# A change to a kernel

A Trainium2 kernel in Tile. Each change is traced through the code before it is run; then its result is given, and at the end why.

## The inputs

From the reference program:

~~~python
D_MODEL = 1024
BATCH = 1
SEQ = 512
DEPTH = 2
GRID_W = 64
CTX_LEN = 256
HEAD_DIM = 64
N_HEADS = D_MODEL // HEAD_DIM
HEADS_A = N_HEADS // 2
HEADS_B = N_HEADS - HEADS_A
GQA_GROUP = 4
KV_A = HEADS_A // GQA_GROUP
KV_B = HEADS_B // GQA_GROUP
WINDOW = 128
Q_BLOCK = 128
HEADS_C = D_MODEL // (2 * HEAD_DIM)
FFN_HIDDEN = ((8 * D_MODEL // 3 + 255) // 256) * 256
ROPE_THETA = 10000.0
EPS = 1e-6
NEG_INF = -1e30
N_EVEN = (DEPTH + 1) // 2
N_ODD = DEPTH // 2
EVEN_IN = (HEADS_A + 2 * KV_A + HEADS_B + 2 * KV_B) * HEAD_DIM
EVEN_OUT = (HEADS_A + HEADS_B) * HEAD_DIM
ODD_IN = 3 * 2 * HEADS_C * HEAD_DIM
ODD_OUT = HEADS_C * 2 * HEAD_DIM
kernel_name = "hybrid_dit_window_axial_diff_prefix"
_drawn_inputs = setup_inputs
def setup_inputs(seed: int = 0) -> dict:
    key = jax.random.key(seed)
    ks = jax.random.split(key, 26)
    f32 = jnp.float32
    def nrm(k, shape, s):
        return jax.random.normal(k, shape, f32) * s
    def gain(k, shape):
        return 1.0 + 0.02 * jax.random.normal(k, shape, f32)
    D, F, d = D_MODEL, FFN_HIDDEN, HEAD_DIM
    return {
        "x": nrm(ks[0], (BATCH, SEQ, D), 1.0),
        "c": nrm(ks[1], (BATCH, D), 1.0),
        "ctx": nrm(ks[2], (BATCH, CTX_LEN, D), 1.0),
        "c_ctx": nrm(ks[3], (D,), 1.0),
        "mod_w": nrm(ks[4], (DEPTH, D, 6 * D), 0.5 * D ** -0.5),
        "mod_b": nrm(ks[5], (DEPTH, 6 * D), 0.02),
        "norm_mix_w": gain(ks[6], (DEPTH, D)),
        "norm_ffn_w": gain(ks[7], (DEPTH, D)),
        "ev_w_in": nrm(ks[8], (N_EVEN, D, EVEN_IN), D ** -0.5),
        "ev_w_out": nrm(ks[9], (N_EVEN, EVEN_OUT, D), EVEN_OUT ** -0.5),
        "ev_qn_a": gain(ks[10], (N_EVEN, d)),
        "ev_kn_a": gain(ks[11], (N_EVEN, d)),
        "ev_qn_b": gain(ks[12], (N_EVEN, d)),
        "ev_kn_b": gain(ks[13], (N_EVEN, d)),
        "ev_sink_a": nrm(ks[14], (N_EVEN, HEADS_A), 0.5),
        "od_w_in": nrm(ks[15], (N_ODD, D, ODD_IN), D ** -0.5),
        "od_w_out": nrm(ks[16], (N_ODD, ODD_OUT, D), ODD_OUT ** -0.5),
        "od_qn": gain(ks[17], (N_ODD, d)),
        "od_kn": gain(ks[18], (N_ODD, d)),
        "od_lq1": nrm(ks[19], (N_ODD, d), 0.1),
        "od_lk1": nrm(ks[20], (N_ODD, d), 0.1),
        "od_lq2": nrm(ks[21], (N_ODD, d), 0.1),
        "od_lk2": nrm(ks[22], (N_ODD, d), 0.1),
        "od_subln": gain(ks[23], (N_ODD, 2 * d)),
        "ffn_w_in": nrm(ks[24], (DEPTH, D, 2 * F), D ** -0.5),
        "ffn_w_out": nrm(ks[25], (DEPTH, F, D), F ** -0.5),
    }
def setup_inputs(seed=0):
    import zlib
    import numpy as np
    out = dict(_drawn_inputs(seed))
    spreads = {}
    factors = {'norm_mix_w': 8.0,
     'norm_ffn_w': 6.625,
     'ev_qn_a': 8.0,
     'ev_kn_a': 8.0,
     'ev_qn_b': 8.0,
     'ev_kn_b': 8.0,
     'ev_sink_a': 8.0,
     'od_qn': 8.0,
     'od_kn': 8.0,
     'od_lq1': 8.0,
     'od_lk1': 8.0,
     'od_lq2': 37.516,
     'od_lk2': 8.0,
     'od_subln': 197.35}
    for name, (base, spread) in spreads.items():
        noise = np.random.default_rng([zlib.crc32(name.encode()), seed]).standard_normal(out[name].shape)
        drawn = base * np.exp(spread * noise) if base else spread * noise
        out[name] = __import__('jax').numpy.asarray(drawn.astype(out[name].dtype))
    for name, factor in factors.items():
        out[name] = (out[name] * factor).astype(out[name].dtype)
    return out
~~~

## The kernel

This version passes the check below. Parts that the changes do not touch are left out, as marked.

~~~python
import math
from contextlib import ExitStack, contextmanager
import numpy as np
import concourse.bass as bass
import concourse.tile as tile
from concourse import mybir
from concourse._compat import with_exitstack
F32 = mybir.dt.float32
F32R = mybir.dt.float32r
BF16 = mybir.dt.bfloat16
AF = mybir.ActivationFunctionType
ALU = mybir.AluOpType
AX = mybir.AxisListType
AP = bass.AP
P = 128
D = 1024
KT = D // P
SEQ = 512
CTX = 256
NT = (SEQ + CTX) // P
NTX = SEQ // P
TOK = SEQ + CTX
HD = 64
FFN = 2816
NF = FFN // P
EPS = 1e-6
NEG = -1e30
GRID_W = 64
THETA = 10000.0
CTX_FIRST = (4, 5, 0, 1, 2, 3)
WBUF = 5
PBUF = 4
MODS0 = (0, 2, 2, 0)
LAM_INIT = 0.8 - 0.6 * math.exp(-0.3)
C_ID, C_S2, C_ONE, C_S4 = 0, 128, 130, 258
C_N = C_S4 + 4
def swap_pairs(ap):
    dims = [list(d) for d in ap.ap]
    step, n = dims[-1]
    return AP(ap.tensor, ap.offset + step, dims[:-1] + [[2 * step, n // 2], [-step, 2]])
def bc(ap, pos, n):
    dims = [list(d) for d in ap.ap]
    return AP(ap.tensor, ap.offset, dims[:pos] + [[0, n]] + dims[pos:])
def dram_rows(ap, n=P):
    return AP(ap.tensor, ap.offset, [[0, n]] + [list(d) for d in ap.ap])
@with_exitstack
def backbone(es: ExitStack, tc: tile.TileContext, x, c, ctx, c_ctx, mod_w, mod_b, norm_mix_w, norm_ffn_w,
             ev_w_in, ev_w_out, ev_qn_a, ev_kn_a, ev_qn_b, ev_kn_b, ev_sink_a,
             od_w_in, od_w_out, od_qn, od_kn, od_lq1, od_lk1, od_lq2, od_lk2, od_subln,
             ffn_w_in, ffn_w_out, consts, masks, rope, out):
    nc = tc.nc
    PSUM = bass.MemoryType.PSUM
    cp = es.enter_context(tc.tile_pool(name="cp", bufs=1))
    keep = es.enter_context(tc.tile_pool(name="keep", bufs=1))
    small = es.enter_context(tc.tile_pool(name="small", bufs=6))
    dram = es.enter_context(tc.tile_pool(name="dram", bufs=1, space=bass.MemoryType.DRAM))
    p_1 = es.enter_context(tc.tile_pool(name="p_1", bufs=1, space=PSUM))
    p_sc = None
    turn = {"acc": 0, "tr": 0, "sum": 0}
    def phase_pool(name, side="left", **kw):
        return tc.tile_pool(name=name, bufs=1, side=side, reuse_waits="tile", **kw)
    class Pool:
        def __init__(self, name, side="left", **kw):
            self.cm = phase_pool(name, side, **kw)
            self.pool = self.cm.__enter__()
        def close(self):
            self.cm.__exit__(None, None, None)
    def raw_tile(shape, name):
        return keep.tile(shape, F32, name=name, tag="raw", bufs=2)
    def acc_tile(name, n=512, one=None):
        if one is None:
            one = turn["acc"] = 1 - turn["acc"]
        return p_1.tile([P, 512], F32, name=name, tag=f"acc{one}")[:, :n]
    def z_tile(name, shape):
        return acc_tile(name).rearrange("p (k c) -> p k c", c=P)
    def tr_tile(name, shape, dt=F32, one=None):
        if one is None:
            one = turn["tr"] = 1 - turn["tr"]
        return p_1.tile(shape, dt, name=name, tag=f"tr{one}")
    @contextmanager
    def behind(*names):
        with ExitStack() as st:
            for name in names:
                if name in turn:
                    st.enter_context(tc.issue_after(turn[name].ins))
            yield
# ... lines 87 to 129 left out
    def mod_steps(l, part, n, new_tile, pool, bank, wide=None, room=("modr", 1)):
# ... lines 131 to 135 left out
        for pc in range(pieces):
            w = new_tile([P, kp, width], "modw")
# ... lines 138 to 146 left out
        yield
# ... lines 148 to 153 left out
    def mod_chunk(*args, **kw):
        for _ in mod_steps(*args, **kw):
            pass
    def mod_stream(groups, pool, bank):
# ... lines 158 to 163 left out
        def load(g, c, pc):
# ... lines 165 to 168 left out
            raws.append((g, c, pc, w))
        def products(g, c, pc, w):
            streams = c[3]
            if not pc:
                accs[c] = [pool.tile([P, width], F32, name="ma", tag="ma", bufs=6) for _ in range(streams)]
# ... lines 174 to 191 left out
            if pc and c == g[-1]:
                full.append(g)
        def sums(g):
            every = [acc for c in g for acc in accs.pop(c)]
# ... lines 196 to 202 left out
            yield
# ... lines 204 to 211 left out
        while pieces or raws or full or rows:
            if rows:
                for _ in rows.pop():
                    pass
            if full:
                rows.append(sums(full.pop()))
                next(rows[0])
            if len(raws) == 2 or not pieces and raws:
                with behind("evac"):
                    products(*raws.pop(0))
            if pieces:
                load(*pieces.pop(0))
            yield
# ... lines 225 to 258 left out
    def norm_steps(t, xt, l, f, pool, tags=(("nh", 2), ("nhc", 2)), room=None, bank=tr_tile, to=None, pool_scale=False):
# ... lines 260 to 262 left out
        halves = hc if isinstance(hc, list) else [hc[:, 0:4], hc[:, 4:8]]
# ... lines 264 to 271 left out
        yield
# ... lines 273 to 287 left out
    def norm_hT(*args, **kw):
        with tc.high_priority(300):
            for _ in norm_steps(*args, **kw):
                pass
    def unit(pool, views, shape, bufs, name, sub=None, new_tile=raw_tile):
        raw = new_tile(shape, name + "r")
        for dst, src in views(raw):
            turn["load"] = nc.sync.dma_start(dst, src)
        p_hi, p_lo = pool if isinstance(pool, tuple) else (pool, pool)
        hi = p_hi.tile(shape, F32R, name=name + "h", tag="whi", bufs=bufs)
        lo = p_lo.tile(shape, F32R, name=name + "l", tag="wlo", bufs=bufs)
        with behind("pool_scale"):
            nc.scalar.copy(hi, raw)
            (sub or nc.vector).tensor_sub(lo, raw, f32(hi))
        return hi, lo
# ... lines 303 to 310 left out
        w = pool.tile([P, 2, HD], F32, name="rw", tag="rw")
# ... lines 312 to 324 left out
        nc.sync.dma_start(rp, rope)
        n = nq + nk
        w = pool.tile([P, 2, 2, HD], F32, name="rw", tag="rw")
        nc.sync.dma_start(w[:, 0, 0, :], dram_rows(wq))
        nc.sync.dma_start(w[:, 0, 1, :], dram_rows(wk))
        nc.vector.tensor_scalar(w[:, 0, 0, :], w[:, 0, 0, :], HD ** -0.5, None, ALU.mult)
        for j in range(2):
            nc.vector.tensor_copy(w[:, 1, j, :].rearrange("p (a b) -> p a b", b=2), swap_pairs(w[:, 0, j, :]))
        tb = pool.tile([P, NTX, 2, n, HD], F32, name="rt", tag="rt")
        wc = pool.tile([P, n, HD], F32, name="rc", tag="rc")
        for j, h0, m in ((0, 0, nq), (1, nq, nk)):
            nc.vector.tensor_copy(wc[:, h0:h0 + m], bc(w[:, 0, j, :], 1, m))
            for i in range(2):
                wj = bc(bc(w[:, i, j, :], 1, m), 1, NTX)
                nc.vector.tensor_tensor(tb[:, :, i, h0:h0 + m], bc(rp[:, :, i, :], 2, m), wj, ALU.mult)
        return wc, tb
    def rotate_all(raw, h0, n, t, wc, tb, pool):
        sq = pool.tile([P, n * HD], F32, name="sq", tag="qz", bufs=2)
        nc.scalar.activation(sq, raw, AF.Square)
        ss = small.tile([P, n], F32, name="qss", tag="qss")
        nc.vector.tensor_reduce(ss, sq.rearrange("p (h d) -> p h d", d=HD), AX.X, ALU.add)
        r = rsqrt(ss, n, 1.0 / HD, "q")
        y = pool.tile([P, n, HD], F32, name="qy", tag="qy", bufs=2)
        rh = raw.rearrange("p (h d) -> p h d", d=HD)
        if t >= NTX:
            nc.vector.tensor_tensor(y, rh, wc[:, h0:h0 + n], ALU.mult)
            return y, r
        z = pool.tile([P, n, HD], F32, name="qz", tag="qz", bufs=2)
        nc.vector.tensor_tensor(z.rearrange("p h (a b) -> p (h a) b", b=2),
                                swap_pairs(raw), tb[:, t, 1].rearrange("p h (a b) -> p (h a) b", b=2), ALU.mult)
        nc.vector.tensor_tensor(y, rh, tb[:, t, 0], ALU.mult)
        nc.vector.tensor_add(y, y, z)
        return y, r
    def rotate(raw, nq, nk, t, w, tb, pool):
        n = nq + nk
        sq = pool.tile([P, n * HD], F32, name="sq", tag="qz", bufs=2)
        nc.scalar.activation(sq, raw, AF.Square)
        ss = small.tile([P, n], F32, name="qss", tag="qss")
        nc.vector.tensor_reduce(ss, sq.rearrange("p (h d) -> p h d", d=HD), AX.X, ALU.add)
        r = rsqrt(ss, n, 1.0 / HD, "q")
        y = pool.tile([P, n, HD], F32, name="qy", tag="qy", bufs=2)
        rh = raw.rearrange("p (h d) -> p h d", d=HD)
        parts = [p for p in ((0, 0, nq), (1, nq, nk)) if p[2]]
        if t >= NTX:
            for j, h0, m in parts:
                nc.vector.tensor_tensor(y[:, h0:h0 + m], rh[:, h0:h0 + m], bc(w[:, j, :], 1, m), ALU.mult)
            return y, r
        z = pool.tile([P, n, HD], F32, name="qz", tag="qz", bufs=2)
        for j, h0, m in parts:
            sn = tb[:, j, t, 1, :].rearrange("p (a b) -> p a b", b=2)
            nc.vector.tensor_tensor(z[:, h0:h0 + m].rearrange("p h (a b) -> p h a b", b=2),
                                    swap_pairs(rh[:, h0:h0 + m]), bc(sn, 1, m), ALU.mult)
            nc.vector.tensor_tensor(y[:, h0:h0 + m], rh[:, h0:h0 + m], bc(tb[:, j, t, 0, :], 1, m), ALU.mult)
        nc.vector.tensor_add(y, y, z)
        return y, r
    def project(ps, t, ws, c0, c1, ks=range(KT)):
        hs = [tile_T(j, t) for j in range(2)]
        for k in ks:
            whi, wlo = ws[k // 2]
            a, b = whi[:, k % 2, c0:c1], wlo[:, k % 2, c0:c1]
            nc.tensor.matmul(ps, hs[0][:, k, :], a, start=k == 0, stop=False)
            nc.tensor.matmul(ps, hs[0][:, k, :], b, start=False, stop=False)
            nc.tensor.matmul(ps, hs[1][:, k, :], a, start=False, stop=k == KT - 1)
    def residual(xt, ps, g, n, pool=None, eng=nc.vector, rb=2):
        tmp = ps if pool is None else pool.tile([P, 512], F32, name="rtmp", tag="rtmp", bufs=rb)
        nc.vector.tensor_mul(tmp, ps, g[:, n * 512:(n + 1) * 512])
        eng.tensor_add(xt[:, n * 512:(n + 1) * 512], xt[:, n * 512:(n + 1) * 512], tmp)
    def split(pool, src, shape, tag, bufs):
        hi = pool.tile(shape, F32R, name=tag + "h", tag=tag + "h", bufs=bufs)
        lo = pool.tile(shape, F32R, name=tag + "l", tag=tag + "l", bufs=bufs)
        turn[tag] = nc.scalar.copy(hi, src), nc.vector.tensor_sub(lo, src, f32(hi))
        return hi, lo
# ... lines 397 to 413 stand in the diff
        qs = {}
        yield qs, kT, vv
        for t in CTX_FIRST:
            ps = acc_tile("inps", 384, one=0) if b or t in CTX_FIRST[-2:] else p_sc.pool.tile([P, 1024], F32, name="inps", tag="sc", bufs=2)[:, :384]
            project(ps, t, ws, 0, 384, range(4))
            yield
            project(ps, t, ws, 0, 384, range(4, KT))
            raw = wp.tile([P, 384], F32, name="qkv", tag="qkv", bufs=2)
            nc.scalar.copy(raw, ps)
            nc.gpsimd.tensor_copy(vv[:, t, :], raw[:, 320:384])
            y, r = rotate(raw[:, 0:320], 4, 1, t, wc, tb, wp)
            nc.gpsimd.tensor_tensor(y, y, bc(r, 2, HD), ALU.mult)
            qd = wp.tile([P, 4, 2, HD], F32R, name="qd", tag="qd", bufs=2)
            nc.scalar.copy(qd[:, :, 0, :], y[:, 0:4])
            nc.vector.tensor_sub(qd[:, :, 1, :], y[:, 0:4], f32(qd[:, :, 0, :]))
            kd = wp.tile([P, 2, 2, HD], F32R, name="kd", tag="kd", bufs=2)
            kb = bc(y[:, 4, :], 1, 2)
            nc.scalar.copy(kd[:, 0], kb)
            nc.gpsimd.tensor_sub(kd[:, 1], kb, f32(kd[:, 0]))
            def turn_q(t=t, qd=qd):
# ... lines 434 to 440 stand in the diff
                pk = tr_tile("kpt", [P, 2, P], F32R)
                for j in range(2):
                    nc.tensor.transpose(pk[:, j, :], kd[:, j].rearrange("p a d -> p (a d)"), identr)
                nc.scalar.copy(kT[:, :, t * P:(t + 1) * P], f32(pk))
            later += [turn_q, turn_k]
            yield
    def attend0(b, t, state, o_t, sink, negsink, mp):
        qs, kT, vv = state
        isA = b < 2
        if t >= NTX:
            xt0, nx = 0, 0
        elif isA:
            xt0 = max(t - 1, 0)
            nx = min(t + 2, NTX) - xt0
        else:
            xt0, nx = 0, NTX
        n = CTX + nx * P
        k0, k1 = xt0 * P, (xt0 + nx) * P
        vt = [4, 5] + list(range(xt0, xt0 + nx))
        masks = []
        if isA and nx and t > 0:
            masks.append((t - 1 - xt0, 0))
        if isA and nx and t < NTX - 1:
            masks.append((t + 1 - xt0, 1))
        P4 = mp.tile([P, 4, TOK], F32, name="Pt", tag="Pt", bufs=2)
        Pt = [P4[:, h, :] for h in range(4)]
        for hp in range(2):
            nm = small.tile([P, 2], F32, name="nm", tag="nm")
            sm = small.tile([P, 2], F32, name="sm", tag="sm")
            hs = 4 * b + 2 * hp
            for hh in range(2):
                sc = p_sc.pool.tile([P, 1024], F32, name="sc", tag="sc", bufs=2)
                q = qs[t][:, 2 * hp + hh, :]
                for s0, c0, c1, last in ((256, SEQ, TOK, True), (512, k0, k1, not masks))[:2 if nx else 1]:
                    for j in range(2):
                        nc.tensor.matmul(sc[:, s0:s0 + c1 - c0], q, kT[:, j, c0:c1], start=j == 0, stop=bool(j and last))
                for a, (kk, mk) in enumerate(masks):
                    nc.tensor.matmul(sc[:, 512 + kk * P:512 + (kk + 1) * P], identb, maskb[:, mk, :],
                                     start=False, stop=a == len(masks) - 1)
                p = Pt[2 * hp + hh]
                s = sc[:, 256:256 + n]
                c1 = slice(hh, hh + 1)
                if isA:
                    mx = small.tile([P, 1], F32, name="mx", tag="mx")
                    nc.vector.tensor_reduce(mx, s, AX.X, ALU.max)
                    nc.vector.scalar_tensor_tensor(nm[:, c1], mx, -1.0, negsink[:, hs + hh:hs + hh + 1],
                                                   ALU.mult, ALU.min)
                else:
                    nc.vector.tensor_reduce(nm[:, c1], s, AX.X, ALU.max, negate=True)
                turn["exp"] = nc.scalar.activation(p[:, :n], s, AF.Exp, bias=nm[:, c1], accum_out=sm[:, c1])
                if not hh:
                    yield
            if isA:
                es_ = small.tile([P, 2], F32, name="es", tag="es")
                nc.gpsimd.tensor_add(es_, nm, sink[:, hs:hs + 2])
                nc.scalar.activation(es_, es_, AF.Exp)
                nc.vector.tensor_add(sm, sm, es_)
            rc = small.tile([P, 2], F32, name="rc", tag="rc")
            nc.vector.reciprocal(rc, sm)
            for hh in range(2):
                p = Pt[2 * hp + hh]
                nc.gpsimd.tensor_scalar(p[:, :n], p[:, :n], rc[:, hh:hh + 1], 1.0, ALU.mult, ALU.mult)
            yield
        av = acc_tile("av", 256, one=1)
        nk = n // P
        for kc in range(nk):
            pt = tr_tile("ppt", [P, 4, P], one=kc % 2)
            cs = slice(kc * P, (kc + 1) * P)
            for h in range(4):
                nc.tensor.transpose(pt[:, h, :], Pt[h][:, cs], ident)
            if kc % 2:
                nc.vector.tensor_copy(P4[:, :, cs], pt)
            else:
                nc.scalar.copy(P4[:, :, cs], pt)
            if kc % 2 or kc == nk - 1:
                yield kc == nk - 1
# ... lines 517 to 538 left out
    def weight1(h, u, wh, sub):
        def views(raw):
            for j in range(3):
                yield raw[:, :, j * P:(j + 1) * P], od_w_in[
                    0, u * 256:(u + 1) * 256, j * D + h * P:j * D + (h + 1) * P].rearrange("(j p) n -> p j n", p=P)
        return unit(wh, views, [P, 2, 384], WBUF, "wi", sub)
    class Proj1:
        def __init__(self, h, ws, tabs, wp, st, qp):
            self.h, self.ws, self.wp, self.qp = h, ws, wp, qp
            self.wc, self.tb = tabs
            self.kT = st.tile([P, 2, TOK], F32R, name="kT", tag="kT")
            self.vv = st.tile([P, NT, P], F32, name="vv", tag="vv")
# ... lines 551 to 553 left out
        def sums(self, t, ps, ks):
            project(ps[:, :self.width(t)], t, self.ws, 384 - self.width(t), 384, ks)
        def finish(self, t, ps):
            n, wp, kT, qs = self.width(t), self.wp.pool, self.kT, self.qs
            m, h0 = (n - P) // HD, 0 if t < NTX else 2
            raw = wp.tile([P, 384], F32, name="qkv", tag="qkv", bufs=4)
            nc.scalar.copy(raw[:, :n], ps[:, :n])
            nc.gpsimd.tensor_copy(self.vv[:, t, :], raw[:, n - P:n])
            y, r = rotate_all(raw[:, :n - P], h0, m, t, self.wc, self.tb, wp)
            nc.gpsimd.tensor_tensor(y, y, bc(r, 2, HD), ALU.mult)
            nq = m - 2
            if nq:
                qd = wp.tile([P, 2, 2, 2, HD], F32R, name="qd", tag="qd", bufs=3)
# ... lines 567 to 569 left out
            kd = wp.tile([P, 2, 2, HD], F32R, name="kd", tag="kd", bufs=3)
            nc.scalar.copy(kd[:, :, 0, :], y[:, nq:nq + 2])
            nc.gpsimd.tensor_sub(kd[:, :, 1, :], y[:, nq:nq + 2], f32(kd[:, :, 0, :]))
            def transposes():
                if nq:
# ... lines 575 to 578 left out
                    qt = self.qp.tile([P, 2, 2, P], F32R, name="qt", tag="qt", bufs=5)
                    nc.scalar.copy(qt, f32(pt))
                    qs[t] = qt
# ... lines 582 to 586 left out
    def attend1(h, t, state, o_t, nlam, subln, mp):
# ... lines 588 to 591 left out
        for a in range(2):
# ... lines 593 to 600 left out
            turn["exp"] = nc.scalar.activation(e, s, AF.Exp, bias=mx[:, a:a + 1], accum_out=sm[:, a:a + 1])
            E.append(e)
# ... lines 603 to 607 left out
        yield
# ... lines 609 to 620 left out
        yield
        av = acc_tile("av", P, one=1)
        for kc, PT in enumerate(pts):
            nc.tensor.matmul(av, PT, vv[:, vt[kc], :], start=kc == 0, stop=kc == NT - 1)
# ... lines 625 to 631 left out
    def out_units(wp, w_out, subs=(nc.gpsimd,), rooms=(raw_tile,)):
        for k in range(KT):
            def views(raw, k=k):
                yield raw, w_out[0, k * P:(k + 1) * P, :]
            yield unit(wp, views, [P, D], 8, "wo", subs[k % len(subs)], rooms[k % len(rooms)])
    class OutProj:
        def __init__(self, l, ws, o_t, xs, pool):
            self.l, self.ws, self.o_t, self.xs, self.g = l, ws, o_t, xs, {}
# ... lines 640 to 656 left out
        def sums(self, t, bank=None, pool=None, add=nc.vector, ns=range(2)):
            ohi, olo = tile_T(0, t), tile_T(1, t)
            for n in ns:
                ps = acc_tile("ops", one=bank)
                for k in range(KT):
                    a, b = (z[:, n * 512:(n + 1) * 512] for z in self.ws[k])
# ... lines 663 to 666 left out
    PRODUCTS = {"P1": ("G1", "B11", 0), "P2": ("G2", "B21", 2), "P3": ("S4", "B22", 1), "P4": ("U2", "T4", 0),
# ... lines 668 to 678 left out
        for th, after in (("1", (last_norm, differences)), ("2", (None, last_difference))):
# ... lines 680 to 682 left out
    def raw_quarters():
        wide = []
        def first_raw(name):
            i = QUARTERS.index(name) % 2
            if not i:
                wide.append(raw_tile([P, 2, 4, P], "wr"))
            return wide[-1][:, i]
        return first_raw
    def gate_up_blocks(l, N, H, order, first_raw, next_raw, ring, ahead, early, tmp, deep, hid, singles, z, after, done=None):
        raw, sums, ops, psum, tmps = {}, {}, {}, {}, {}
# ... lines 693 to 697 left out
        need = list(dict.fromkeys((f, uses(f, p)) for f, p in steps))
        loaded = 0
        lows = set()
        def load(f):
            nonlocal loaded
            while loaded <= min(f, NF - 1):
# ... lines 704 to 710 left out
        def source(n):
# ... lines 712 to 720 left out
            else:
                w = tr_tile("ws", [P, 4, P])
# ... lines 723 to 749 left out
        def product(f, p):
# ... lines 751 to 755 left out
            else:
                _, b, i = PRODUCTS[p]
# ... lines 758 to 774 left out
            elif p == "P5":
                copied("s5")
            elif p == "P6":
                copied("s2")
            elif p in ("P2", "P3"):
# ... lines 780 to 783 left out
            elif p == "P7":
                tmps[f, "c2"] = bank(f, 0)[:, N:2 * N] if N <= 256 else small_tile()
                nc.vector.tensor_add(tmps[f, "c2"], ps, tmps[f, "s5"])
            elif p == "P4":
# ... lines 788 to 793 left out
            elif p[:2] == "G2":
                tmps[f, "sg"] = small_tile()
                nc.scalar.activation(tmps[f, "sg"], ps, AF.Silu)
            elif p[:2] == "U2":
# ... lines 798 to 802 left out
        while n < len(QUARTERS) + 2:
            with behind(*((after,) if n >= len(early) else ())):
                operand(n)
            n += 1
        for s in order:
# ... lines 808 to 811 left out
            for _ in range(2 if i > 2 else 0):
# ... lines 813 to 815 left out
                elif n == len(early) + ahead:
# ... lines 817 to 823 left out
        held = 2
        g = [gate_row(0, 5, i, pool) for i in range(2)]
        for p, tiles in enumerate(((4, 5, 0), (1, 2, 3))):
# ... lines 827 to 865 left out
    def way_out1(xs, hidr, pool, places_w, places_h):
# ... lines 867 to 869 left out
        held = 4
        ready = {}
        def ready_hid(f):
            def views(raw):
                yield raw, ffn_w_out[1, f * P:(f + 1) * P, :]
# ... lines 875 to 880 left out
            else:
                w = [z.rearrange("p (k c) -> p k c", k=4) for z in unit(pool, views, [P, D], 5, "wd")]
# ... lines 883 to 895 left out
            for i in range(len(places)):
                sums(f, i)
        for f in range(NF - held, NF):
            ready_hid(f)
        for i, (t, n) in enumerate(places):
            for f in range(NF - held, NF):
                sums(f, i)
            residual(xs[t], banks[i], g, n)
            nc.sync.dma_start(out[0, t * P:(t + 1) * P, n * 512:(n + 1) * 512], xs[t][:, n * 512:(n + 1) * 512])
    class Pairs:
        def __init__(self):
            self.new = self.last = None
        def push(self, gen):
            self.flush()
            self.new, self.last = gen, self.new
            next(gen)
            if self.last:
                next(self.last)
        def step(self):
            next(self.new)
            self.flush()
        def flush(self):
            for _ in self.last or ():
                pass
            self.last = None
        def end(self):
            self.flush()
            for _ in self.new:
                pass
    class Staggered:
        def __init__(self):
            self.last = ()
        def push(self, gen):
            next(gen)
            self.flush()
            self.last = gen
        def flush(self):
            for _ in self.last:
                pass
            self.last = ()
    def start_tile(shape, name):
        return start.pool.tile(shape, F32, name=name, tag="mw", bufs=6)
    def start_mod(n):
        for part in range(2):
            mod_chunk(0, part, n, raw_tile if n == 3 and part == 0 else start_tile, start.pool, f"acc{part}", p_sc)
    p_sc = Pool("p_sc0", space=PSUM)
    wp = Pool("mw0", "right")
    xs = {t: load_x(t) for t in CTX_FIRST[:2]}
    start_mod(0)
    start_mod(1)
    xs.update({t: load_x(t) for t in CTX_FIRST[2:]})
    xT = start.pool.tile([P, KT, TOK], F32, name="xT")
    for t in CTX_FIRST:
        h = start.pool.tile([P, D], F32, name="nh", tag="nh", bufs=2)
        ss = small.tile([P, 1], F32, name="nss", tag="nss")
        nc.scalar.activation(h, xs[t], AF.Square, accum_out=ss)
        nc.vector.tensor_scalar(h, xs[t], rsqrt(ss, 1, 1.0 / D, "n"), None, ALU.mult)
        for g in range(2):
            pt = tr_tile("npt", [P, 4, P])
            for k in range(4):
                nc.tensor.transpose(pt[:, k, :], h[:, (4 * g + k) * P:(4 * g + k + 1) * P], ident)
            nc.scalar.copy(xT[:, 4 * g:4 * g + 4, t * P:(t + 1) * P], pt)
    start_mod(2)
    start_mod(3)
    for k in range(KT):
        for i, (s0, s1) in ((1, (SEQ, TOK)), (0, (0, SEQ))):
            nc.vector.tensor_scalar(xT[:, k, s0:s1], xT[:, k, s0:s1], aff[0][:, 0, k, i:i + 1],
                                    modc[0][:, 0, k, i:i + 1], ALU.mult, ALU.add)
        for s0, s1, ks in ((SEQ, TOK, slice(k - 1, k + 1)), (0, SEQ, slice(k, k + 1))):
            if s0 == 0 or k % 2:
                hi, lo = (cols_T(j, s0, s1)[:, ks, :] for j in range(2))
# ... lines 967 to 973 stand in the diff
    at = Pool("mix0")
    sink = at.pool.tile([P, 8], F32, name="sink")
    nc.sync.dma_start(sink, dram_rows(ev_sink_a[0]))
    negsink = at.pool.tile([P, 8], F32, name="negsink")
# ... lines 978 to 990 stand in the diff
    def scores0(i):
        if i not in attend:
            b, t = steps[i]
            attend[i] = attend0(b, t, state, o_t, sink, negsink, at.pool)
        next(attend[i])
    turned_all = set()
    def transposes0(i):
        if i in attend and i not in turned_all:
            if next(attend[i]):
                turned_all.add(i)
# ... lines 1001 to 1011 stand in the diff
                mod_runs.append(mod_steps(*mods.pop(0), raw_tile, at.pool, "acc0"))
                next(mod_runs[-1])
    def mod_ends():
        while mod_runs:
            for _ in mod_runs.pop(0):
# ... lines 1017 to 1066 stand in the diff
                if b == 1 and j == NT - 1:
                    mod_ends()
                    for k in range(2):
                        gate_mem(0, 2, k)
                if j == NT - 1:
                    state = nxt
                continue
            if t == 0:
                transposes0(i - 1)
                scores0(i)
                scores0(i)
                transposes0(i - 1)
                mod_ends()
                mod_run(1)
                scores0(i)
                transposes0(i - 1)
                scores0(i)
                values0(i - 1)
                mod_ends()
                wp.close()
                even.close()
# ... lines 1088 to 1107 stand in the diff
                room = [z[:, 0] for z in ctx_room([P, 1, KT, P], F32, "nroom")]
            if t > 2:
                oproj.sums(t - 3, 0, ns=range(1, 2))
            if t > 3:
                for _ in norm_steps(t - 4, xs[t - 4], 0, 1, None, room=room):
                    pass
            values0(i - 1)
            if t == NT - 1:
                open_ctx()
            oproj.operand(t - 1)
        i = len(steps) - 1
        transposes0(i)
        oproj.sums(3, 0, ns=range(1))
        transposes0(i)
        transposes0(i)
        values0(i)
        oproj.operand(NT - 1)
        odd.close()
        at.close()
        half = TOK // 2
        nh_tiles = half // P
        blk = Pool("blk0")
        rawh = Pool("rawh0")
        b2 = [[blk.pool.tile([P, 4, half], F32R, name=f"b{kh + 1}2{j}") for j in range(2)] for kh in range(2)]
        rh = [rawh.pool.tile([P, 4, half], F32, name=f"rawh{kh}") for kh in range(2)]
        wide = rawh.pool.tile([P, 4 * half], F32, name="nhs")
        with behind("exp"):
            nc.scalar.activation(small.tile([P, 1], F32, name="nss", tag="nss"), neghalf[:, 0:1], AF.Silu)
        norms = {}
        def norm0(t):
            h = wide[:, :D].rearrange("p (k c) -> p k c", c=P)
            c0 = (t if t >= nh_tiles else NT - 1) * P - half
            to = {"to": lambda j, g: b2[g][j][:, :, c0:c0 + P]} if t >= nh_tiles else {}
            norms[t] = norm_steps(t, xs[t], 0, 1, None, room=(h, [z[:, :, c0:c0 + P] for z in rh]),
                                  bank=tr_tile if t < NT - 1 else z_tile, **to)
            with tc.high_priority(300):
                if t < NT - 1:
                    for _ in norms[t]:
                        pass
                else:
                    next(norms[t])
        oproj.sums(3, 1, ns=range(1, 2))
        norm0(2)
        oproj.sums(4, 0, ns=range(1))
        oproj.sums(4, 1, ns=range(1, 2))
        norm0(3)
        oproj.sums(5, 0, ns=range(1))
        norm0(4)
        oproj.sums(5, 1, ns=range(1, 2))
        norm0(5)
    opa.close()
    wp.close()
    p_sc.close()
    singles = Pool("singles0", space=PSUM)
    blkt = Pool("blkt0", "right")
    ring = Pool("ring0", "right")
    tmp = Pool("tmp0", "right")
    t13 = [[blkt.pool.tile([P, 4, half], F32R, name=f"t{i}{j}") for j in range(2)] for i in (1, 3)]
    rows4 = [z.rearrange("p k c -> p (k c)") for z in ctx_room([P, KT, TOK - SEQ], F32R, "hTt")]
    t2 = [z[:, :4 * half].rearrange("p (k c) -> p k c", c=half) for z in rows4]
    H = {f"B{kh + 1}1": [hT[j][0][:, 4 * kh:4 * kh + 4, 0:half] for j in range(2)] for kh in range(2)}
    H |= {"B12": b2[0], "B22": b2[1], "T1": t13[0], "T2": t2, "T3": t13[1], "T4": b2[0]}
    mods0 = []
    def last_norm():
        with tc.high_priority(300):
            for _ in norms[NT - 1]:
                pass
    def differences():
        t1 = wide.rearrange("p (k c) -> p k c", c=half)
        (h11, l11), (b12, b22) = (f32(z) for z in H["B11"]), rh
        with tc.high_priority(300):
            nc.vector.tensor_sub(t1, b12, h11)
            nc.gpsimd.tensor_sub(b12, b22, b12)
            nc.vector.tensor_sub(t1, t1, l11)
            split_into(H["T1"], t1)
            nc.vector.tensor_sub(b22, b22, t1)
            split_into(H["T2"], b22)
            split_into(H["T3"], b12)
    def last_difference():
# ... lines 1187 to 1193 left out
        mods0.append(Pool("mods0"))
# ... lines 1195 to 1199 left out
    def hid_store(f, th):
        nc.sync.dma_start(hidm[f][:, th * half:(th + 1) * half], stage.pop((f, th)))
# ... lines 1202 to 1205 left out
    groups.append([(1, 2, n, 1) for n in range(4)])
    streams = {}
    def mod_hook():
        if not streams:
            streams[0] = mod_stream(groups, mods0[0].pool, lambda: "acc1")
        if next(streams[0], True):
            if gates:
                gate_mem(*gates.pop(0), "acc1")
# ... lines 1214 to 1216 left out
    if True:
# ... lines 1218 to 1231 left out
        def finish_norm(t):
            def call():
                with tc.high_priority(300):
                    for _ in late_norms[t]:
                        pass
            return call
        def done0(t, n):
# ... lines 1239 to 1242 left out
            if t in (4, 5, 0):
                late_norms[t] = norm_steps(t, xs[t], 1, 0, out0.pool, (("nh", 2), ("nhc", 1)))
                with tc.high_priority(300):
                    next(late_norms[t])
# ... lines 1247 to 1252 left out
        def mod_hook1(p, f):
            turn["pass"] = p
            if f % 10 < 9 if p == 0 else f > 7:
                next(streams[1], None)
        ws1 = []
        def small_loads():
            ws1.append(lambda_rows(cp))
        def early_weight(u):
            return lambda: ws1.append(weight1(0, u, (whi.pool, wlo.pool), nc.gpsimd))
        hooks = {(1, 0): [open_ctx], (1, 3): [finish_norm(4)], (1, 5): [finish_norm(5)], (1, 7): [finish_norm(0)],
                 (1, 8): [small_loads], (1, 10): [lambda: ws1.append(head_tables(wt.pool, od_qn[0], od_kn[0], 2, 2))]}
# ... lines 1264 to 1269 left out
    wp = Pool("mw1", "right")
    wh = (whi.pool, wlo.pool)
    lqk, tabs = ws1[:2]
    del ws1[:2]
    fp.close()
    at = Pool("mix1")
# ... lines 1276 to 1279 left out
    def new_head(ws):
        h = len(state)
        state.append(Proj1(h, ws, tabs, wp, states[(7 - h) % 3].pool, at.pool))
    def halves():
        for h in range(1, 8):
            new_head([weight1(h, u, wh, nc.gpsimd) for u in range(4)])
            for t in CTX_FIRST:
                ps = acc_tile("inps", one=0)
                state[h].sums(t, ps, range(4))
                yield t
                state[h].sums(t, ps, range(4, KT))
                late.append((count + 5, state[h].finish(t, ps)))
                yield t
    todo = halves()
    def step():
        nonlocal count
        t = next(todo, None)
        count += 1
        return t
    def turned(always=False):
        if late and (always or late[0][0] <= count):
            late.pop(0)[1]()
    def last_norm0(t):
        h, hc = (raw_tile([P, KT, P], "nhc") if t == 2 and i else keep.tile([P, KT, P], F32, name="nh", tag="xo", bufs=6)
                 for i in range(2))
        with tc.high_priority(300):
            for _ in norm_steps(t, xs[t], 1, 0, None, room=(h, hc), pool_scale=True):
                pass
    if True:
# ... lines 1309 to 1314 left out
        def ready(t):
            late.append((0, first.finish(t, banks[t])))
# ... lines 1317 to 1336 left out
        with behind("load"):
# ... lines 1338 to 1345 left out
        def scores(i):
            h, t = divmod(i, NTX)
            attend[i] = attend1(h, t, state[h], o_t, nlam, subln, at.pool)
            next(attend[i])
        def transposed(i):
            next(attend[i])
        def values(i):
            if i in attend:
                for _ in attend.pop(i):
# ... lines 1355 to 1371 left out
        while late:
            turned(True)
        wp.close()
# ... lines 1375 to 1378 left out
        wp = Pool("w1", "right")
        scores(last + 1)
        units = out_units(wp.pool, od_w_out, (nc.gpsimd, nc.vector), (raw_tile, raw_tile, lambda shape, name:
                       wp.pool.tile(shape, F32, name=name, tag="wor", bufs=1)))
        ws = list(units)
# ... lines 1384 to 1388 left out
        oproj = OutProj(1, ws, o_t, xs, opa.pool)
# ... lines 1390 to 1408 left out
        def slot(name, pool, shape=(P, 4, SEQ), dtype=F32):
            return pool.pool.tile(list(shape), dtype, name=name, tag="hid", bufs=3)
        with behind("exp"):
# ... lines 1412 to 1415 left out
        def normed(t, stop=None):
# ... lines 1417 to 1419 left out
            with tc.high_priority(300):
                if stop:
                    next(norms[t])
                else:
                    for _ in norms[t]:
# ... lines 1425 to 1435 left out
    wp.close()
# ... lines 1437 to 1439 left out
    first.append(slot("first1", high, (P, 4, 4, P), F32R))
# ... lines 1441 to 1512 left out
_INS = ["x", "c", "ctx", "c_ctx", "mod_w", "mod_b", "norm_mix_w", "norm_ffn_w",
        "ev_w_in", "ev_w_out", "ev_qn_a", "ev_kn_a", "ev_qn_b", "ev_kn_b", "ev_sink_a",
# ... lines 1515 to 1517 left out
def kernel(**inputs):
    import concourse.bacc as _bacc
    import concourse.tile as _tile
    from concourse import mybir as _mybir
    from concourse.bass_utils import run_bass_kernel_spmd as _run
# ... lines 1523 to 1525 left out
    for name in _INS:
        a = np.ascontiguousarray(inputs[name])
        arrays[f"in_{name}_dram"] = a
        args.append(nc.dram_tensor(f"in_{name}_dram", a.shape, _mybir.dt.from_np(a.dtype), kind="ExternalInput").ap())
    for i, (shape, dtype) in enumerate(_OUTS):
        dt = _mybir.dt.from_np(np.dtype(dtype))
        args.append(nc.dram_tensor(f"out_{i}_dram", shape, dt, kind="ExternalOutput").ap())
# ... lines 1533 to 1537 left out
~~~

## The check

Each version is built for the chip and then run in the instruction-level simulator with its race detector on. The run must end, and the outputs must be finite and agree with the reference within bounds. A version can fail by a data race, a semaphore race, a deadlock, NaN or inf, wrong values, a read of memory that it has not written, or a refusal by the build. The simulator fills memory that was never written with NaN and refuses most reads of bytes that still belong to an earlier tile. Tile gives a tile its slot at its first write; tiles of one tag take their slots in the order in which the code first writes them, while other ready work may be reordered; a deadlock over slots is found when the kernel is built.

## Change 1, to the kernel above

~~~diff
--- before.py
+++ after.py
@@ -397,17 +397,15 @@
     def weights0(b, wp, subs, new_tile=raw_tile):
         qc, kc, vc = ((b * 256, 512 + 64 * b, 640 + 64 * b) if b < 2 else
                       (768 + (b - 2) * 256, 1280 + 64 * (b - 2), 1408 + 64 * (b - 2)))
-        ws = []
         for u in range(4):
             def views(raw, u=u):
                 for c0, c1, s in ((0, 256, qc), (256, 320, kc), (320, 384, vc)):
                     yield raw[:, :, c0:c1], ev_w_in[0, u * 256:(u + 1) * 256, s:s + c1 - c0].rearrange(
                         "(j p) n -> p j n", p=P)
-            ws.append(unit(wp, views, [P, 2, 384], WBUF, "wi", subs[u % len(subs)], new_tile))
-        return ws
+            yield unit(wp, views, [P, 2, 384], WBUF + 1, "wi", subs[u % len(subs)], new_tile)
     def tables0(j, tabs, wp):
         tabs[j] = rope_tables(wp, *((ev_qn_a[0], ev_kn_a[0]) if j == 0 else (ev_qn_b[0], ev_kn_b[0])))
-    def in_proj0(b, ws, tabs, wp, st, qp, later):
+    def in_proj0(b, ws, tabs, wp, st, later):
         wc, tb = tabs[b // 2]
         kT = st.tile([P, 2, TOK], F32R, name="kT", tag="kT")
         vv = st.tile([P, NT, HD], F32, name="vv", tag="vv")
@@ -434,7 +432,7 @@
                 pt = tr_tile("qpt", [P, 4, P], F32R)
                 for h in range(4):
                     nc.tensor.transpose(pt[:, h, :], qd[:, h].rearrange("p a d -> p (a d)"), identr)
-                qt = qp.tile([P, 4, P], F32R, name="qt", tag="qt", bufs=6)
+                qt = st.tile([P, 4, P], F32R, name="qt", tag="qt", bufs=6)
                 nc.scalar.copy(qt, f32(pt))
                 qs[t] = qt
             def turn_k(t=t, kd=kd):
@@ -967,7 +965,7 @@
                 nc.scalar.copy(hi, xT[:, ks, s0:s1])
                 (nc.gpsimd if s0 else nc.vector).tensor_sub(lo, xT[:, ks, s0:s1], f32(hi))
     mods = [(0, part, n) for part in (2, 3, 4) for n in range(4)]
-    ws = weights0(0, wp.pool, (nc.vector,), start_tile)
+    ws = list(weights0(0, wp.pool, (nc.vector,), start_tile))
     tabs = {}
     tables0(0, tabs, wp.pool)
     start.close()
@@ -978,13 +976,22 @@
     nc.vector.tensor_scalar(negsink, sink, -1.0, None, ALU.mult)
     odd = Pool("odd0")
     even = Pool("even0")
-    due = []
-    proj = in_proj0(0, ws, tabs, wp.pool, even.pool, wp.pool, due)
+    due, made = [], 0
+    proj = in_proj0(0, ws, tabs, wp.pool, even.pool, due)
     state = next(proj)
-    for _ in range(2 * NT - 4):
-        next(proj)
+    def half0(n=1):
+        nonlocal made
+        for _ in range(n):
+            while made % 2 and len(due) > 2:
+                due.pop(0)()
+            next(proj)
+            made += 1
+    def turned0():
         if len(due) > 2:
             due.pop(0)()
+    for _ in range(2 * NT - 4):
+        half0()
+        turned0()
     o_t = [keep.tile([P, KT, P], F32, name=f"o{t}", tag="xo", bufs=6) for t in range(NT)]
     steps = [(b, t) for b in range(4) for t in (CTX_FIRST if b < 3 else range(NT))]
     attend, mod_runs = {}, []
@@ -1001,11 +1008,6 @@
     def values0(i):
         for _ in attend.pop(i, ()):
             pass
-    def half0(n):
-        for _ in range(n):
-            if len(due) > 2:
-                due.pop(0)()
-            next(proj, None)
     def mod_run(n):
         for _ in range(n):
             if mods:
@@ -1017,50 +1019,37 @@
                 pass
     manual = tc.manual_schedule(engines={mybir.EngineType.PE})
     manual.__enter__()
-    HALVES = ((2, 2, 2, 4, 2, 4), (2, 2, 2, 2, 2, 2), (2, 2, 4, 2, 2, 0))
+    HALVES = ((2, 2, 3, 3, 3, 3), (2, 2, 2, 2, 2, 2), (2, 2, 2, 3, 2, 1))
     RUNS = ((0, 0, 1, 1, 1, 0), (0, 1, 1, 1, 1, 1), (0, 0, 0, 1, 1, 1))
+    units = weights0(1, wp.pool, (nc.gpsimd, nc.vector))
+    ws = [next(units) for _ in range(2)]
     if True:
         for i, (b, t) in enumerate(steps):
             j = i % NT
-            if j == 0 and b < 3:
+            if j == (0 if b else 2) and b < 3:
                 if b == 1:
                     tables0(1, tabs, wp.pool)
-                ws = weights0(b + 1, wp.pool, (nc.gpsimd, nc.vector))
-            if i == 0:
-                for n in range(2):
-                    scores0(i)
-                    scores0(i)
-                    half0(1)
-            if j == (0 if b else 2) and b < 3:
-                proj = in_proj0(b + 1, ws, tabs, wp.pool, (even if b % 2 else odd).pool,
-                                (wp if b % 2 else odd).pool, due)
+                ws += units
+                proj = in_proj0(b + 1, ws, tabs, wp.pool, (even if b % 2 else odd).pool, due)
                 nxt = next(proj)
+            if j == 4 and b < 2:
+                units = weights0(b + 2, wp.pool, (nc.gpsimd, nc.vector))
+                ws = [next(units) for _ in range(2)]
             if b < 3:
                 n = HALVES[b][j]
-                if j:
-                    scores0(i)
-                    mod_ends()
-                    scores0(i)
-                    half0((n + 1) // 2)
-                    transposes0(i - 1)
-                    scores0(i)
-                    transposes0(i - 1)
-                    scores0(i)
-                    transposes0(i - 1)
-                    half0(n // 2)
-                    values0(i - 1)
-                elif i:
-                    scores0(i)
-                    mod_ends()
-                    scores0(i)
-                    transposes0(i - 1)
-                    scores0(i)
-                    transposes0(i - 1)
-                    scores0(i)
-                    half0(n // 2)
-                    transposes0(i - 1)
-                    values0(i - 1)
-                    half0(n // 2)
+                scores0(i)
+                mod_ends()
+                scores0(i)
+                half0((n + 1) // 2)
+                transposes0(i - 1)
+                scores0(i)
+                transposes0(i - 1)
+                scores0(i)
+                transposes0(i - 1)
+                half0(n // 2)
+                turned0()
+                values0(i - 1)
+                turned0()
                 mod_run(RUNS[b][j])
                 while b == 2 and j == NT - 1 and due:
                     due.pop(0)()
@@ -1088,20 +1077,27 @@
                 wp = Pool("w0", "right")
                 opa = Pool("opa", "right")
                 xs = [None] * NT
-                units = out_units(wp.pool, ev_w_out, (nc.gpsimd, nc.vector))
+                units = out_units(wp.pool, ev_w_out, (nc.vector,))
                 ws = [next(units) for _ in range(2)]
                 oproj = OutProj(0, ws, o_t, xs, opa.pool)
                 continue
+            scores0(i)
             if t < 3:
                 with behind("exp"):
-                    ws += [next(units) for _ in range(3)]
-            scores0(i)
+                    ws.append(next(units))
             scores0(i)
             if t > 2:
+                with behind("exp"):
+                    ws += units
                 oproj.sums(t - 3, 0, ns=range(1))
             transposes0(i - 1)
-            scores0(i)
+            if t > 2:
+                scores0(i)
             transposes0(i - 1)
+            if t < 3:
+                scores0(i)
+                with behind("exp"):
+                    ws.append(next(units))
             scores0(i)
             transposes0(i - 1)
             if t == 4:
~~~

### Trace

1. The hunks, in order.
- `weights0` becomes a generator; tags `whi`/`wlo` go from 5 to 6 slots of [P,2,384].
- `in_proj0` loses `qp`; `qt` (6 slots) comes from `st`.
- The first call is wrapped in `list`.
- `half0` gains the counter `made`, a bare `next(proj)`, and a drain before odd halves; `turned0` is new; the old `half0` goes.
- `HALVES` takes odd entries; weights are fetched at j == 4 and finished at j == 2 or 0; one common body replaces the j branches, so `values0(i - 1)` follows the second `half0`.
- Output weights are fetched as 2, then one at a time, then the rest; the low parts move to VectorE; `scores0` calls move.

2. Does `ws` hold four units whenever a projection uses it? For b=0, `list` gives four. Block 1 takes two before the loop, and `ws += units` at i=2 adds two before `in_proj0`. Block 2 takes two at b=0, j=4 and two at b=1, j=0; block 3 likewise. At j=4 `ws` is rebound to a new list, while the running generator keeps the old list as its own argument. Four each.

3. Can the six weight slots block? Units 0-3 are block 0, 4-5 start block 1. Units 6-7 reuse slots of units 0-1, and are written at i=2, after block 0's projection ends. Units 8-9 (b=0, j=4) replace units 2-3, units 10-11 (b=1, j=0) replace 4-5, whose block ended at b=0, j=5. The same shift holds for 12-15. Growth is two slots of 2*384*4 = 3072 bytes, 6144 bytes per partition. `qt` moves 6*4*128*4 = 12288 bytes out of `wp` into `even`. The full total cannot be formed from the printed lines.

4. Can bare `next(proj)` raise StopIteration? After the state, `in_proj0` yields 2*6 = 12 times. Block 0: 8 in the prelude plus 2+2 at i=0,1 gives 12. Block 1: 3+3+3+3 = 12. Block 2: 6*2 = 12. Block 3: 2+2+2+3+2+1 = 12. A thirteenth call never comes.

5. `qd` and `kd` have two slots: is `turn_q` of tile t-2 always issued before tile t is written? A second half runs with `made` odd, and `while made % 2 and len(due) > 2` leaves at most one pair, that of t-1. After it `due` has at most four entries. At i=2, `made` 12, 13, 14: the second half at 13 sees two entries and leaves four, and two `turned0` calls leave two. At i=3, `made` 15 leaves four, 16 is a first half, 17 pops two and then appends two. The two-slot tags are safe.

6. Are `kT` and `qs` complete when read? At i=2 (t=0) the scores need key tiles 0 and 1. After i=1 only the pair of tile 3 is in `due`. Tile 3's key is first needed at t=2 (i=4), and its turn goes out at i=2. At b=2, j=2 all keys are needed, and the two `turned0` at j=0 have issued tile 3. Nothing unwritten is read.

7. `vv` has one slot per pool. At b=1, j=0, the second half writes block 2's `vv` in `even`, before `values0(i - 1)` reads block 0's. Does PE stall ahead of those reads? Between them PE has the projection and one or two turns of block 1's tile 3, whose `qd`/`kd` were written earlier. None needs the new `vv`; the GpSimd copy can remain pending while other ready work goes on. No cycle follows from this alone.

8. Now odd counts against the accumulation bank. For b >= 1, `ps = acc_tile("inps", 384, one=0)`, tag `acc0` of `p_1`, which has bufs=1. The first half runs `project(..., range(4))`, yields, and the second half adds `range(4, KT)` into the same tile. At i=2 n=3: `half0(2)` takes `made` 12 to 14, `half0(1)` takes it to 15. Block 1's tile 5 now stands with k 0..3 summed in `acc0` and its remaining matmuls and `nc.scalar.copy(raw, ps)` unissued.

9. What comes next? `mod_run(RUNS[0][2])` with value 1 makes `mod_steps(*mods.pop(0), raw_tile, at.pool, "acc0")` and advances it to its yield. At i=3 the order is `scores0(i)`, `mod_ends()`, `scores0(i)`, and only then `half0(2)`, which holds the second part of the open tile. So the whole modulation chunk, on bank `acc0`, is written before `inps` is finished. Before the change, each block had its halves paired when `mod_run` and `mod_ends` were reached: 2 gives 1+1, 4 gives 2+2, so `acc0` was free.

10. Can both live in `acc0`? Two tiles share one slot; the modulation tile gets it only when every accessor of `inps` is done. These include matmuls that come later on PE. `tc.manual_schedule(engines={mybir.EngineType.PE})` keeps PE in code order, so the modulation matmul stands in front of the matmuls that would free its bank. That is a cycle over a slot. The Trainium skill's page "PSUM — Partial Sum Buffer" says TensorE matmuls start and complete in program order, so nothing on the chip loosens it either. The lines of `mod_steps` that write the bank (138-153) are left out; the bank argument, and the absence of the `wide` pool that `start_mod` passes, are what point to a PE write into `acc0`.

11. Other odd places: i=4 leaves `made` 21, with `RUNS[0][4]` = 1, and i=5 calls `mod_ends` first. In b=2, j=3 leaves 45 with a run of 1, and j=4 leaves 47 with another. Each repeats the pattern.

12. Output weights at b=3: 2 at t=0, 2 each at t=1 and t=2, then `ws += units` at t=3 gives 8, before `oproj.sums(0)`. `OutProj` received the same list and both `append` and `+=` change it in place. The four `scores0` calls remain four on either side of t=3.

13. Weighing: counts, turns and weights close. The open half-sum in `acc0` across `mod_run` and `mod_ends` does not close, and it arises on every schedule because PE order is fixed. The forecast is a slot deadlock found at build, first at i=3, with the unseen body of `mod_steps` as the remaining doubt.

Verdict before the run: it deadlocks (chance of passing: 24 in 100).

### Result

The version deadlocked.

~~~text
DeadlockException: Deadlock detected!
Tile rw_1813 (needed by I-1814, InstDMACopy from kernel.py::312) is waiting for a slot of tag 'rw' (without tag= or offset=, a tile's tag is its name) of pool 'mw0' (bufs=1); all of that tag's slots are held by rw_474.
Tile modw_1368 (needed by I-1369, InstDMACopy from kernel.py::138) is waiting for a slot of tag 'raw' of pool 'keep' (bufs=2); all of that tag's slots are held by modw_1147, modw_1153.
Tile mod_1146 (needed by I-1149, InstMatmult from kernel.py::143) is waiting for a slot of tag 'acc0' of pool 'p_1' (bufs=1); all of that tag's slots are held by inps_1117.
If the tiles on a line above must be live at the same time, raise bufs= for their tag or give some of them another tag.
  line 1529, in kernel: with _tile.TileContext(nc, schedule_with_timeline_sim=True) as tc:
~~~

## Trying a fix

Steps 8 to 11 found it. `mod_1146` (I-1149, line 143) wants the one slot of `acc0`, held by `inps_1117`, block 1's half-summed tile 5. `modw_1368` waits behind `modw_1147` and `modw_1153`; `rw_1813` waits because that tile's `rotate` still needs `rw_474`. Runs must start where `made` is even.

~~~diff
--- before.py
+++ after.py
@@ -1021,5 +1021,5 @@
     manual.__enter__()
     HALVES = ((2, 2, 3, 3, 3, 3), (2, 2, 2, 2, 2, 2), (2, 2, 2, 3, 2, 1))
-    RUNS = ((0, 0, 1, 1, 1, 0), (0, 1, 1, 1, 1, 1), (0, 0, 0, 1, 1, 1))
+    RUNS = ((0, 1, 0, 1, 0, 1), (0, 1, 1, 1, 1, 1), (0, 1, 1, 0, 0, 1))
     units = weights0(1, wp.pool, (nc.gpsimd, nc.vector))
     ws = [next(units) for _ in range(2)]
~~~

Block 0's runs now start with `made` at 12, 18 and 24, and block 2's at 40, 42 and 48; each `mod_ends` comes before the next half. The counts stay 3, 5 and 3, so eight chunks still precede `gate_mem`, and the odd `HALVES` remain. Raw tiles are written in another order, but their matmuls precede later needs. The unseen space total, 6144 bytes larger, and left-out lines are the main risk; a pass is the likelier outcome. Chance of passing: 77 in 100.

The patched version passed the check.

The run confirms that the build finishes and the check passes; the patched version was not run on a chip. The patch cures the fault and keeps the odd `HALVES`, but gives up starting chunks beside an open half at i=2 and i=4 and, in block 2, at j=3 and j=4. That `inps` is tile 5, and the `rotate` reading of the `rw` wait, rest partly on left-out lines.

## Why change 1 failed

The deciding rule is that a tile cannot enter a one-slot tag while the instructions that free the slot stand behind its own first write in a fixed order. The slot count comes from the code and the message, the fixed PE order from `manual_schedule`. Before the change even half counts protected these lines: each `mod_run` and `mod_ends` found block b >= 1's sums closed.

On a chip. The build stops while the instructions are being ordered, so no program exists and nothing reaches a chip.

The trace in hindsight. The forecast was right about the deadlock and its cause. Steps 8 to 10 decided it.

One false statement is in step 13: "first at i=3". The message places the stuck matmul at kernel.py::143, among the left-out lines before the yield of `mod_steps`, so `mod_run` already issues it at i=2, if the open tile is the one from that turn, as is likely. The matmuls that would free the bank come only at i=3.

The recounts hold: `made` is 12, 15, 18, 21, 24 from i=1 to i=5, and 38, 40, 42, 45, 47, 48 over b=2.

Step 10 rested on left-out lines for the PE write; the message confirms it. Step 7's doubt about `vv` is settled for this check: the patched version still projects half of block 2's first tile before and half after the transposes, both ahead of `values0(i - 1)`. Step 3's open space total is settled too, since the patched version builds with the six weight slots. The odd places in step 11 remain there (`made` is still 21, 45 and 47) but are harmless, since their `RUNS` entries are now 0.

To carry over. When a change makes the number of half-steps per turn odd, list every place where an accumulation is left open and check that no other user of its one-slot PSUM tag is issued there while PE order is fixed.
